# A change to a kernel

A Trainium2 kernel in raw Bass. Each change is traced through the code before it is run; then its result is given, and at the end why.

## The inputs

From the reference program:

~~~python
D_MODEL = 2048
BATCH = 1
SEQ = 256
DEPTH = 2
MIX_WIDTH = D_MODEL
EPS = 1e-6
LRU_WIDTH = MIX_WIDTH // 2
LRU_BLOCKS = 8
LRU_BLOCK_W = LRU_WIDTH // LRU_BLOCKS
CONV_W = 4
LRU_C = 8.0
MLSTM_WIDTH = MIX_WIDTH // 2
MLSTM_HEADS = 4
MLSTM_DV = MLSTM_WIDTH // MLSTM_HEADS
MLSTM_DK = MLSTM_DV // 2
MLSTM_QK = MLSTM_HEADS * MLSTM_DK
MLSTM_CHUNK = 128
AB_IN = 2 * LRU_WIDTH + 2 * MLSTM_QK + 2 * MLSTM_WIDTH + 2 * MLSTM_HEADS
SB_HEADS = 16
SB_HEAD_DIM = MIX_WIDTH // SB_HEADS
SB_BLOCK = 128
FFN_HIDDEN = ((8 * D_MODEL // 3 + 255) // 256) * 256
kernel_name = "hybrid_rglru_mlstm_stickbreaking_adaln"
_drawn_inputs = setup_inputs
def setup_inputs(seed: int = 0) -> dict:
    key = jax.random.key(seed)
    ks = jax.random.split(key, 24)
    f32 = jnp.float32
    ne, no = (DEPTH + 1) // 2, DEPTH // 2
    def nrm(k, shape, scale):
        return jax.random.normal(k, shape, f32) * scale
    u = jax.random.uniform(ks[13], (ne, LRU_WIDTH), f32, 0.9, 0.999)
    mlstm_gate_b = jnp.stack([nrm(ks[14], (ne, MLSTM_HEADS), 0.1),
                              jax.random.uniform(ks[15], (ne, MLSTM_HEADS), f32, 3.0, 6.0)], axis=1)
    return {
        "x": nrm(ks[0], (BATCH, SEQ, D_MODEL), 1.0),
        "c": nrm(ks[1], (BATCH, D_MODEL), 1.0),
        "ada_w": nrm(ks[2], (DEPTH, 2, D_MODEL, 3 * D_MODEL), 0.5 * D_MODEL ** -0.5),
        "ada_b": nrm(ks[3], (DEPTH, 2, 3 * D_MODEL), 0.02),
        "norm_g": 1.0 + nrm(ks[4], (DEPTH, 2, D_MODEL), 0.02),
        "final_g": 1.0 + nrm(ks[5], (D_MODEL,), 0.02),
        "ffn_w1": nrm(ks[6], (DEPTH, D_MODEL, FFN_HIDDEN), D_MODEL ** -0.5),
        "ffn_w3": nrm(ks[7], (DEPTH, D_MODEL, FFN_HIDDEN), D_MODEL ** -0.5),
        "ffn_w2": nrm(ks[8], (DEPTH, FFN_HIDDEN, D_MODEL), FFN_HIDDEN ** -0.5),
        "ab_w_in": nrm(ks[9], (ne, D_MODEL, AB_IN), D_MODEL ** -0.5),
        "ab_w_out": nrm(ks[10], (ne, MIX_WIDTH, D_MODEL), MIX_WIDTH ** -0.5),
        "lru_conv_w": nrm(ks[11], (ne, CONV_W, LRU_WIDTH), CONV_W ** -0.5),
        "lru_conv_b": nrm(ks[12], (ne, LRU_WIDTH), 0.02),
        "lru_gate_w": nrm(ks[16], (ne, 2, LRU_BLOCKS, LRU_BLOCK_W, LRU_BLOCK_W), LRU_BLOCK_W ** -0.5),
        "lru_gate_b": nrm(ks[17], (ne, 2, LRU_WIDTH), 0.02),
        "lru_lambda": jnp.log(u) - jnp.log1p(-u),
        "mlstm_gate_b": mlstm_gate_b,
        "mlstm_norm_g": 1.0 + nrm(ks[18], (ne, MLSTM_WIDTH), 0.02),
        "sb_w_qkv": nrm(ks[19], (no, D_MODEL, 3 * SB_HEADS * SB_HEAD_DIM), D_MODEL ** -0.5),
        "sb_w_out": nrm(ks[20], (no, SB_HEADS * SB_HEAD_DIM, D_MODEL), (SB_HEADS * SB_HEAD_DIM) ** -0.5),
    }
def setup_inputs(seed=0):
    import zlib
    import numpy as np
    out = dict(_drawn_inputs(seed))
    spreads = {}
    factors = {'norm_g': 4.498,
     'final_g': 7.544,
     'lru_conv_b': 8.0,
     'lru_gate_b': 8.0,
     'mlstm_norm_g': 27.36}
    for name, (base, spread) in spreads.items():
        noise = np.random.default_rng([zlib.crc32(name.encode()), seed]).standard_normal(out[name].shape)
        drawn = base * np.exp(spread * noise) if base else spread * noise
        out[name] = __import__('jax').numpy.asarray(drawn.astype(out[name].dtype))
    for name, factor in factors.items():
        out[name] = (out[name] * factor).astype(out[name].dtype)
    return out
~~~

## The kernel

This version passes the check below. Parts that the changes do not touch are left out, as marked.

~~~python
from contextlib import ExitStack
import concourse.bass as bass
from concourse import mybir
ALU = mybir.AluOpType
ACT = mybir.ActivationFunctionType
AX = mybir.AxisListType
F32 = mybir.dt.float32
F32R = mybir.dt.float32r
P = 128
T = 256
D = 2048
KT = D // P
# ... lines 13 to 15 left out
HM = 4
DK = 128
DV = 256
DH = 128
LT = 8
LRU_C = 8.0
GROUPS = [16, 16, 12]
CH = 4
HALF = D // 2
HK = KT // 2
NEVER = -1e30
CREDIT = 4
# ... lines 28 to 30 left out
FFN_BODIES = sum(UP) + DOWN * len(GROUPS)
IN0 = 0
OUT0 = IN0 + 10
FFN0 = OUT0 + DOWN
IN1 = FFN0 + FFN_BODIES
OUT1 = IN1 + 12
FFN1 = OUT1 + DOWN
# ... lines 38 to 43 stand in the diff
            body(i + first, kind, q, i + i0, i * (units // 2) + pair, units)
    def ffn(first, layer):
        up, down = f"up{layer}", f"down{layer}"
        def group(q, pair, units):
            b = q * (UP[0] + DOWN) + first
            with eng.Fori(0, UP[0]) as i:
                body(b + i, up, q, i, pair + i, units)
# ... lines 51 to 72 left out
    between("gelu", None)
    bodies(IN0 + 4, 2, "qk", 24, 4)
    bodies(IN0 + 6, 2, "v", 28, 4)
    between("gates", None)
    bodies(IN0 + 8, 2, "o", 32, 4)
    between("mlstm", None)
    bodies(OUT0, DOWN, "out0", 36, 2)
# ... lines 80 to 90 stand in the diff
    between("norm", 4)
def split_lead(n, s):
    return n + (s + 2) // CH, (s + 2) % CH
def bass_trunk(nc, xT, c_row, wts, ada, ada_b, norm_g, wgate, conv, lru_w, lru_b, lam, gate_b, mnorm_g, out):
    with ExitStack() as ctx:
        def sb(name, shape, dt=F32):
            return ctx.enter_context(nc.sbuf_tensor(name, shape, dt))
        def sem(name):
            return ctx.enter_context(nc.semaphore(name))
        ps = ctx.enter_context(nc.psum_tensor("ps", [P, 8, 512], F32))
        x = sb("x", [P, KT, T])
        hn = sb("hn", [P, KT, 2, T], F32R)
        mid = sb("mid", [P, KT, 2, T], F32R)
        raw = sb("raw", [P, CH, D])
        whigh = sb("whigh", [P, 4, HALF], F32R)
        wlow = sb("wlow", [P, 4, HALF], F32R)
        adaw = sb("adaw", [P, 2, D])
        cact = sb("cact", [P, D])
        work = sb("work", [P, 34, T])
# ... lines 110 to 116 left out
        ident = sb("ident", [P, P])
# ... lines 118 to 122 left out
        lamb = sb("lamb", [P, LT])
        lamt = sb("lamt", [P, 4, LT])
        lruc = sb("lruc", [P, 2, LT])
        mng = sb("mng", [P, 8])
        gb = sb("gb", [HM, 2])
        gtok = sb("gtok", [P, 2, 8])
        gcol = sb("gcol", [P, 2, HM])
# ... lines 130 to 136 stand in the diff
            silu_ready hidden_product hidden_high hidden_ready
# ... lines 138 to 152 stand in the diff
        def m_score(h):
            return flat(work[:, 27 + 2 * (h % 2):29 + 2 * (h % 2), :])
        def m_floor_row(h):
            return rstd[:, :] if h % 2 else work[:, 31, :]
        s_vtok = flat(work[:, 12:16, :]).rearrange("p (j n) -> p j n", j=2)
        def s_soft(w):
            return flat(work[:, 16 + 3 * w:19 + 3 * w, :]).rearrange("p (h n) -> p h n", h=2)
# ... lines 160 to 181 left out
        def _(sp):
            sp.dma_start(cact[:, :], c_row.to_broadcast([P, D])).then_inc(S["c_loaded"], 16)
            def body(n, kind, q, i, pair, units):
                for s in range(CH):
                    if units >= 0:
                        sp.wait_ge(S["low_ready"], n * 8 + 2 * s + 2)
                        sp.dma_start(raw[:, s, :], wts[bass.ds(n * CH + s + CH, 1), :, :].rearrange("a p n -> p (a n)"))\
                          .then_inc(weight_loaded[s], 16)
                    for u in range(s * units // CH, (s + 1) * units // CH):
                        sp.wait_ge(S["unit_done"], pair * 2 + u + 1)
                        sp.dma_start(adaw[:, u % 2, :], ada[bass.ds(pair * 2 + u, 1), :, :].rearrange("a p n -> p (a n)"))\
                          .then_inc(ada_loaded[u % 2], 16)
            def between(name, c):
                if name == "prologue":
                    for u in range(EARLY):
                        place, loaded, before = unit_place(u)
                        if before:
                            sp.wait_ge(S["unit_done"], u - 4 + 3)
                        sp.dma_start(place, ada[u, :, :]).then_inc(loaded, 16)
                        if u == 3:
                            for s in range(2):
                                sp.dma_start(raw[:, s, :], wts[s, :, :]).then_inc(weight_loaded[s], 16)
                        if u == 15:
                            sp.dma_start(x[:, :, :], xT).then_inc(S["x_loaded"], 16)
                    for s in range(2, CH):
                        sp.wait_ge(S["unit_done"], EARLY - CH + s + 3)
                        sp.dma_start(raw[:, s, :], wts[s, :, :]).then_inc(weight_loaded[s], 16)
                if name == "norm" and c == 4:
                    for j in range(4):
                        sp.wait_ge(S["final_ready"], 4 * j + 4)
                        sp.dma_start(out[:, 4 * j:4 * j + 4, :], x[:, 4 * j:4 * j + 4, :]).then_inc(S["stored"], 16)
                    sp.wait_ge(S["stored"], 64)
            run_stream(sp, body, between)
        @block.gpsimd
        def _(pool):
# ... lines 217 to 228 left out
            def squares(norm):
                if norm:
                    pool.wait_ge(S["variance_ready"], norm)
                    pool.wait_ge(S["chunks_evicted"], LAST_UPDATE[norm] * CH + 1 + CREDIT)
# ... lines 233 to 235 left out
                with pool.Fori(0, KT) as m:
                    xm = x[:, bass.ds(m, 1), :].rearrange("p a t -> p (a t)")
                    if norm:
                        pool.wait_ge(S["chunks_evicted"], m + LAST_UPDATE[norm] * CH + 1 + CREDIT)
                    pool.wait_ge(S["square_step"], m * 2 + 33 * norm + 1)
                    pool.tensor_tensor(square, xm, xm, ALU.mult).then_inc(S["square_step"], 1)
                    pool.wait_ge(S["square_step"], m * 2 + 33 * norm + 2)
                    pool.tensor_tensor(squares_sum, squares_sum, square, ALU.add).then_inc(S["square_step"], 1)
# ... lines 244 to 250 stand in the diff
                            for block in (slice(0, P), slice(T, T + P)):
                                m = s_soft(w)[:, h, block]
                                pool.affine_select(out=m, in_=m, compare_op=ALU.is_gt, fill=0.0, base=0,
                                                   pattern=[[1, P]], channel_multiplier=-1).then_inc(S["s_masked"], 1)
            between("norm", 0)
# ... lines 256 to 262 stand in the diff
        def _(act):
            def split(n, s):
                act.wait_ge(weight_loaded[s], weight_count(n, s))
                for h in range(2):
                    act.wait_ge(S["halves_multiplied"], n * 8 + 2 * s + h + 1)
                    act.activation(whigh[:, (2 * s + h) % 4, :], raw[:, s, h * HALF:(h + 1) * HALF], ACT.Copy)\
                       .then_inc(S["high_ready"], 1)
            def body(n, kind, q, i, pair, units):
# ... lines 271 to 276 stand in the diff
            def norm(i):
                act.wait_ge(S["variance_ready"], i + 1)
                act.wait_ge(S["consts_ready"], 5)
                if i:
                    act.wait_ge(S["hn_ready"], KT * i)
                act.activation(rstd[:, :], ps[:, 7, 0:T], ACT.Sqrt, scale=1.0 / D, bias=epsb[:, 0:1]).then_inc(S["std_ready"], 1)
                if i < 4:
                    for k in range(KT):
                        act.wait_ge(S["scaled_ready"], KT * i + k + 1)
                        act.activation(hn[:, k, 0, :], work[:, k, :], ACT.Identity, bias=mod_vec(3 * i)[:, k:k + 1])\
                           .then_inc(S["hn_high_ready"], 1)
            def between(name, c):
                if name == "start":
                    for k, (dst, src) in enumerate(((gains[:, :, :], norm_g), (mod[:, :], ada_b), (wg_raw[:, :, :], wgate),
                                                    (convw[:, :, :], conv), (lrub[:, :, :], lru_b), (lamb[:, :], lam),
                                                    (gb[:, :], gate_b), (mng[:, :], mnorm_g))):
                        act.dma_start(dst, src).then_inc(S["small_loaded"], 16)
                    act.dma_start(flat(GW), lru_w).then_inc(S["lru_w_loaded"], 16)
# ... lines 295 to 297 left out
                    act.activation(wg[:, :, 0, :], wg_raw[:, :, :], ACT.Copy).then_inc(S["gate_w_high"], 1)
                    act.wait_ge(S["lam_abs"], 1)
                    act.activation(lamt[:, 1, :], lamt[:, 0, :], ACT.Exp, scale=-1.0).then_inc(S["lam_exp"], 1)
# ... lines 301 to 305 left out
                elif name == "lru":
                    act.wait_ge(S["lam_ready"], 1)
                    for n in range(LT):
# ... lines 309 to 312 left out
                        act.activation(bank[:, T:2 * T], bank[:, T:2 * T], ACT.Tanh, scale=0.5,
                                       bias=lrub[:, 1, n:n + 1])
                        act.wait_ge(S["act_chain"], 2 * n + 1)
                        act.activation(XA[:, n, :], W8[:, n, :], ACT.Exp, scale=lruc[:, 0, n:n + 1],
                                       bias=lruc[:, 0, n:n + 1]).then_inc(S["act_chain"], 1)
                        act.wait_ge(S["act_chain"], 2 * n + 2)
                        act.activation(W8[:, n, :], W8[:, n, :], ACT.Tanh, scale=lruc[:, 1, n:n + 1],
# ... lines 320 to 331 stand in the diff
                    act.activation(row(2), row(2), ACT.Ln, bias=ones[0:HM, 0:1]).then_inc(S["forget_log"], 1)
                elif name == "mlstm":
                    def squared(h):
                        den = ps[:, 2, (h % 2) * T:(h % 2) * T + T]
# ... lines 336 to 338 left out
                        act.activation(m_score(h), work[:, h:h + 5:4, :], ACT.Square).then_inc(S["m_squared"], 1)
# ... lines 340 to 352 left out
                    squared(HM - 1)
                    act.activation(flat(XC), flat(XC), ACT.Tanh, scale=0.5).then_inc(S["o_ready"], 1)
                    act.wait_ge(S["m_meansq"], HM)
                    act.activation(work[:, 24:28, :], ps[:, 3:8:4, :], ACT.Sqrt, scale=1.0 / DV, bias=epsb[:, 0:1])\
# ... lines 357 to 380 stand in the diff
            links = [0]
            def link(ins):
                links[0] += 1
                ins.then_inc(S["dve_chain"], 1)
                dve.wait_ge(S["dve_chain"], links[0])
            def split(n, s):
                for h in range(2):
                    dve.wait_ge(S["high_ready"], n * 8 + 2 * s + h + 1)
                    half = (2 * s + h) % 4
                    dve.tensor_tensor(wlow[:, half, :], raw[:, s, h * HALF:(h + 1) * HALF], whigh[:, half, :].bitcast(F32),
                                      ALU.subtract).then_inc(S["low_ready"], 1)
            def add_unit(place, u, first):
                if u == 0 and first is not None:
                    dve.wait_ge(S["mod_added"], first)
                dve.tensor_tensor_reduce(out=place, in0=place, in1=cact[:, :], scale=1.0, scalar=0.0, op0=ALU.mult,
                                         op1=ALU.add, accum_out=dots[:, u:u + 1]).then_inc(S["unit_done"], 1)
            def add_to_mod(first, units):
                dve.wait_ge(S["unit_done"], first + units + 2)
                columns = mod[:, bass.ds(first, units)]
                dve.tensor_tensor(columns, columns, dots[:, 0:units], ALU.add).then_inc(S["mod_added"], units)
# ... lines 401 to 406 left out
            def sum_halves(dst, s):
                dve.tensor_reduce(dst, halves_sum(s), AX.X, ALU.add).then_inc(S["chunks_evicted"], 1)
            def update_x(n, s, kind, q, i):
# ... lines 410 to 414 left out
                tmp = work[:, 8 + s, :]
                xm = x[:, m, :].rearrange("p a t -> p (a t)")
                dve.scalar_tensor_tensor(tmp, ps[:, s, 0:T], gate, xm, ALU.mult, ALU.add).then_inc(S["half_added"], 1)
                dve.wait_ge(S["half_added"], count + 1)
                dve.scalar_tensor_tensor(xm, ps[:, s, T:2 * T], gate, tmp, ALU.mult, ALU.add).then_inc(S["chunks_evicted"], 1)
            def body(n, kind, q, i, pair, units):
                for s in range(CH):
# ... lines 422 to 430 stand in the diff
                            sum_halves(work[:, j, :], s)
                            units_of(pair, units, s)
                        else:
                            layer = int(kind[2])
                            tile = i * 2 + j
                            count = q * GROUPS[0] + i * 2 + (layer * FT + j)
                            sum_halves(work[:, 4 + j, :], s)
                            units_of(pair, units, s)
                            dve.wait_ge(S["silu_ready"], count + 1)
                            dve.wait_ge(S["chunks_evicted"], n * CH + s + 1 + CREDIT)
                            dve.tensor_tensor(work[:, 6 + j, :], work[:, 2 + j, :], work[:, 4 + j, :], ALU.mult)\
                               .then_inc(S["hidden_product"], 1)
                            dve.wait_ge(S["hidden_product"], count + 1)
                            high = mid[:, bass.ds(tile, 1), 0, :].rearrange("p a t -> p (a t)")
                            low = mid[:, bass.ds(tile, 1), 1, :].rearrange("p a t -> p (a t)")
                            dve.tensor_copy(high, work[:, 6 + j, :]).then_inc(S["hidden_high"], 1)
                            dve.wait_ge(S["hidden_high"], count + 1)
                            dve.tensor_tensor(low, work[:, 6 + j, :], high.bitcast(F32), ALU.subtract).then_inc(S["hidden_ready"], 1)
                    else:
                        update_x(n, s, kind.replace("short", ""), q, i)
                    if kind[:2] != "up":
                        units_of(pair, units, s)
                if units > 0:
                    add_to_mod(pair * 2, units)
            def norm(i):
# ... lines 456 to 462 left out
                if i == 4:
                    for k in range(KT):
                        dve.scalar_tensor_tensor(x[:, k, :], x[:, k, :], gains[:, 4, k:k + 1], rstd[:, :],
                                                 ALU.mult, ALU.mult).then_inc(S["final_ready"], 1)
                    return
                dve.wait_ge(S["slope_ready"], i + 1)
                def low(k):
                    dve.wait_ge(S["hn_high_ready"], KT * i + k + 1)
                    dve.scalar_tensor_tensor(hn[:, k, 1, :], work[:, k, :], mod_vec(3 * i)[:, k:k + 1],
                                             hn[:, k, 0, :].bitcast(F32), ALU.add, ALU.subtract).then_inc(S["hn_ready"], 1)
                for k in range(KT):
                    dve.scalar_tensor_tensor(work[:, k, :], x[:, k, :], slope[:, k:k + 1], rstd[:, :], ALU.mult, ALU.mult)\
                       .then_inc(S["scaled_ready"], 1)
                    if k:
                        low(k - 1)
                low(KT - 1)
            def between(name, c):
# ... lines 480 to 485 stand in the diff
                    dve.tensor_tensor(wg[:, :, 1, :], wg_raw[:, :, :], wg[:, :, 0, :].bitcast(F32), ALU.subtract)\
                       .then_inc(S["gate_w_ready"], 1)
                    dve.tensor_scalar(lrub[:, :, :], lrub[:, :, :], 0.5, None, ALU.mult)
                    dve.tensor_scalar(mng[:, :], mng[:, :], 0.5, None, ALU.mult)
                    dve.wait_ge(S["lam_exp"], 1)
                    e, t, s, s2 = lamt[:, 1, :], lamt[:, 2, :], lamt[:, 0, :], lamt[:, 3, :]
                    link(dve.tensor_scalar(t, e, 2.0, None, ALU.add))
# ... lines 493 to 502 left out
                    dve.tensor_scalar(lruc[:, 1, :], t, -LRU_C / 2, None, ALU.mult).then_inc(S["lam_ready"], 1)
# ... lines 504 to 516 left out
                elif name == "lru":
                    dve.wait_ge(S["chunks_evicted"], (IN0 + 2) * CH + CREDIT)
                    for n in range(LT):
                        link(dve.tensor_scalar(XC[:, n, :], XA[:, n, :], convw[:, n, 3:4], convw[:, n, 4:5], ALU.mult, ALU.add))
                        for back in (1, 2, 3):
                            ins = dve.scalar_tensor_tensor(XC[:, n, back:T], XA[:, n, 0:T - back], convw[:, n, 3 - back:4 - back],
# ... lines 523 to 525 left out
                        ins.then_inc(S["conv_ready"], 1)
                    for n in range(LT):
                        bank = ps[:, 4 + n % 2, :]
                        dve.wait_ge(S["lru_a_ready"], n + 1)
                        dve.wait_ge(S["conv_ready"], LT)
# ... lines 531 to 536 left out
                    dve.wait_ge(S["lru_in_gated"], LT)
                    link(dve.scalar_tensor_tensor(flat(XC), flat(W8), 0.5, flat(XC), ALU.mult, ALU.mult))
                    for n in range(LT):
                        dve.tensor_tensor_scan(W8[:, n, :], XA[:, n, :], XC[:, n, :], 0.0, ALU.mult, ALU.add)\
                           .then_inc(S["lru_state"], 1)
                    dve.wait_ge(S["lru_state"], LT)
                elif name == "gelu":
                    dve.wait_ge(S["gelu_ready"], 1)
                    link(dve.tensor_tensor(flat(W8), flat(W8), flat(XC), ALU.mult))
                    link(dve.tensor_copy(mid[:, 0:8, 0, :], W8[:, :, :]))
                    dve.tensor_tensor(mid[:, 0:8, 1, :], W8[:, :, :], mid[:, 0:8, 0, :].bitcast(F32), ALU.subtract)\
                       .then_inc(S["mixer_low"], 1)
                    dve.wait_ge(S["mixer_low"], 1)
                elif name == "gates":
                    dve.wait_ge(S["gates_summed"], 1)
                    for j in range(2):
# ... lines 553 to 560 stand in the diff
                    link(dve.tensor_scalar(row(0), ps[0:HM, 4, T:2 * T], gb[:, 1:2], None, ALU.add))
                    dve.scalar_tensor_tensor(row(1), row(0), -1.0, row(0), ALU.mult, ALU.max).then_inc(S["forget_abs"], 1)
                    link(dve.tensor_scalar(row(0), row(0), 0.0, None, ALU.min))
                    dve.wait_ge(S["forget_log"], 1)
                    link(dve.tensor_tensor(row(0), row(0), row(2), ALU.subtract))
                    dve.wait_ge(S["consts_ready"], 5)
                    link(dve.tensor_tensor_scan(row(2), row(0), row(4), 0.0, ALU.add, ALU.add))
# ... lines 568 to 574 left out
                elif name == "mlstm":
                    def scored(h):
# ... lines 577 to 579 left out
                        dve.scalar_tensor_tensor(m_score(h)[:, 0:T + P], ps[:, 6, 0:T + P], float(DK) ** -0.5,
                                                 m_weight(h)[:, 0:T + P], ALU.mult, ALU.mult).then_inc(S["m_scored"], 1)
# ... lines 582 to 598 left out
                    for v in range(2):
                        o = XC[:, v:8:2, :]
                        ins = dve.scalar_tensor_tensor(o, o, 1.0, work[:, 4 * v:4 * v + 4, :], ALU.add, ALU.mult)
                    link(ins)
                    dve.wait_ge(S["m_roots"], 1)
                    link(dve.reciprocal(flat(work[:, 24:28, :]), flat(work[:, 24:28, :])))
                    for j in range(8):
                        dve.scalar_tensor_tensor(XC[:, j, :], XC[:, j, :], mng[:, j:j + 1], work[:, 24 + j // 2, :],
                                                 ALU.mult, ALU.mult).then_inc(S["m_out"], 1)
# ... lines 608 to 631 stand in the diff
                    pe.wait_ge(S["chunks_evicted"], n * CH + s + 1)
                    for h in range(2):
                        pe.wait_ge(S["low_ready"], n * 8 + 2 * s + h + 1)
                        half = (2 * s + h) % 4
                        for k in range(min(HK, kts - h * HK)):
                            kk = h * HK + k
                            if kind[:4] == "down":
# ... lines 639 to 644 stand in the diff
                            w = slice(k * P, k * P + P)
                            pe.matmul(ps[:, s, :], whigh[:, half, w], src[:, kk, :, :], start=kk == 0, stop=False,
                                      skip_group_check=True)
                            ins = pe.matmul(ps[:, s, T:2 * T], wlow[:, half, w], src[:, kk, 0, :], start=False,
                                            stop=kk == kts - 1, skip_group_check=True)
                        ins.then_inc(S["halves_multiplied"], 1)
            def between(name, c):
                if name == "start":
                    pe.sem_inc(S["halves_multiplied"], CREDIT)
# ... lines 654 to 666 left out
                elif name == "gates":
                    pe.wait_ge(S["gate_w_ready"], 1)
                    pe.wait_ge(S["lru_root_in"], LT)
                    for j in range(2):
                        for k in range(KT):
                            tok = slice(j * P, j * P + P)
                            pe.matmul(ps[:, 5, 16 * j:16 * j + 16], hn[:, k, 0, tok], wg[:, k, :, :], start=k == 0, stop=False,
                                      skip_group_check=True)
# ... lines 675 to 685 stand in the diff
                            ins = pe.matmul(ps[0:HM, 4, which * T + j * P:which * T + j * P + P], gtok[:, j, HM * which:HM * which + HM],
                                            ident[:, :], start=True, stop=True)
                    ins.then_inc(S["gate_rows"], 1)
                    pe.wait_ge(S["decay_rows"], 1)
# ... lines 690 to 697 stand in the diff
                    def head_row(h):
                        return ident[0:HM, h:h + 1].to_broadcast([HM, P])
                    def scores(h):
                        if h:
# ... lines 702 to 715 left out
                    def products(h):
# ... lines 717 to 720 left out
                        for v in range(2):
                            col = h * DV + v * P
                            ins = causal(ps[:, h % 2, v * T:v * T + T], [t[:, col:col + P] for t in vtok], m_score(h))
                        ins.then_inc(S["m_products"], 1)
                    def meansq(h):
                        pe.wait_ge(S["m_squared"], h + 1)
                        pe.wait_ge(S["m_floor"], h // 2 * 2 + 2)
                        dst = ps[:, 3 + 4 * (h // 2), (h % 2) * T:(h % 2) * T + T]
# ... lines 729 to 735 left out
                    for h in range(2, HM):
                        scores(h)
                        meansq(h - 2)
                        products(h - 1)
                    meansq(2)
                    products(3)
# ... lines 742 to 755 stand in the diff
                            pe.matmul(ps[:, 4 + h, 0:T], k[:, 0:P], q, start=True, stop=False, skip_group_check=True)
# ... lines 757 to 764 stand in the diff
                            pe.matmul(z[:, 0:T], tri[:, :], soft[:, 0:T], start=False, stop=False, skip_group_check=True)
                            pe.matmul(z[:, P:T], minus[:, :], soft[:, T:T + P], start=False, stop=False, skip_group_check=True)
                            pe.matmul(z[:, T:T + P], tri[:, :], soft[:, T:T + P], start=False, stop=False, skip_group_check=True)
# ... lines 768 to 785 stand in the diff
    import numpy as np
    import concourse.bacc as bacc
    from concourse.bass_utils import run_bass_kernel_spmd as run
    def chunks(w):
        k, n = w.shape
        return w.reshape(k // P, P, n // P, P).transpose(2, 1, 0, 3).reshape(n // P, P, k)
    x, ada_w, w_in = np.asarray(x), np.asarray(ada_w), np.asarray(ab_w_in)[0]
# ... lines 793 to 795 left out
    def put(c):
        wts[at[0]:at[0] + c.shape[0], :, :c.shape[2]] = c
        at[0] += c.shape[0]
    def put_ffn(layer):
        first = 0
        for n in GROUPS:
            cols = slice(first * P, (first + n) * P)
# ... lines 803 to 816 stand in the diff
        a = np.asarray(a).reshape(lead, -1, P)
        return np.ascontiguousarray(a.transpose(2, 0, 1))
    data = {
        "xT": np.ascontiguousarray(x[0].T.reshape(KT, P, T).transpose(1, 0, 2)),
        "c_row": np.asarray(c).reshape(1, D),
        "wts": wts,
        "ada": np.ascontiguousarray(ada_w.reshape(4, D, 3 * D).transpose(0, 2, 1)).reshape(12 * KT, P, D),
# ... lines 824 to 841 left out
~~~

## The check

Each version is built for the chip and then run in the instruction-level simulator with its race detector on. The run must end, and the outputs must be finite and agree with the reference within bounds. A version can fail by a data race, a semaphore race, a deadlock, NaN or inf, wrong values, a read of memory that it has not written, or a refusal by the build. The simulator fills memory that was never written with NaN and refuses most reads of bytes that still belong to an earlier tile.

## Change 1, to the kernel above

~~~diff
--- before.py
+++ after.py
@@ -38,6 +38,9 @@
 BODIES = FFN1 + FFN_BODIES
 LAST_UPDATE = [None, OUT0, FFN0 + FFN_BODIES - DOWN, OUT1, BODIES - DOWN]
 UPDATES = {"out0": 0, "down0": KT, "out1": KT * 4, "down1": KT * 5}
+STORED = {"x_branch": (0, 4, 0, 4, 1.0), "y_branch": (8, 4, 8, 4, 1.0), "qk": (0, 4, 16, 4, 1.0),
+          "o": (8, 4, 24, 4, 1.0), "q": (0, 0, 32, 8, float(DH) ** -0.5), "k": (4, 0, 36, 8, 1.0)}
+TOKENS = ("v", "vs")
 def run_stream(eng, body, between):
     def bodies(first, count, kind, pair=0, units=0, q=0, i0=0):
         with eng.Fori(0, count) as i:
@@ -80,11 +83,20 @@
     between("norm", 1)
     ffn(FFN0, 0)
     between("norm", 2)
-    with eng.Fori(0, 4) as g:
-        b = g * 3 + IN1
-        for j, kind in enumerate(("q", "k", "vs")):
-            body(b + j, kind, 0, 0, g * 3 + (72 + j), 2)
-        between("attend", g)
+    body(IN1, "q", 0, 0, 72, 2)
+    with eng.Fori(0, 3) as g:
+        b = g * 3 + (IN1 + 1)
+        body(b, "k", 0, g, g * 3 + 73, 2)
+        between("scores", g)
+        body(b + 1, "vs", 0, g, g * 3 + 74, 2)
+        between("sums", g)
+        body(b + 2, "q", 0, g + 1, g * 3 + 75, 2)
+        between("values", g)
+    body(IN1 + 10, "k", 0, 3, 82, 2)
+    between("scores", 3)
+    body(IN1 + 11, "vs", 0, 3, 83, 2)
+    between("sums", 3)
+    between("values", 3)
     bodies(OUT1, DOWN, "out1", 84, 2)
     between("norm", 3)
     ffn(FFN1, 1)
@@ -130,7 +142,7 @@
         weight_loaded = [sem(f"weight_loaded{s}") for s in range(CH)]
         ada_loaded = [sem(f"ada_loaded{s}") for s in range(2)]
         names = """c_loaded x_loaded small_loaded lru_w_loaded stored
-            high_ready low_ready halves_multiplied chunks_evicted half_added
+            high_ready low_ready halves_multiplied chunks_evicted half_added half_stored
             unit_done mod_added c_ready consts_ready
             square_step variance_ready std_ready rstd_ready slope_ready scaled_ready
             hn_high_ready hn_ready final_ready
@@ -138,15 +150,17 @@
             gate_w_high gate_w_ready lam_abs lam_exp lam_ready
             conv_ready lru_gates_ready lru_a_ready lru_in_gated lru_root_in lru_roots lru_state gelu_ready
             mixer_low
-            gates_summed gate_tokens gate_rows v_turned v_token_a v_token_b forget_abs forget_exp forget_log
+            gates_summed gate_tokens gate_rows forget_abs forget_exp forget_log
             decay_rows gate_cols gate_cols_read m_scores_raw m_weights m_floor m_scored m_products m_den_abs m_normed
             m_squared m_meansq m_roots m_rstd o_ready m_out m_high
-            s_v_turned s_v_token s_q_scaled s_scores s_abs s_exp1 s_log s_softplus s_masked s_logits s_probs
+            s_scores s_abs s_exp1 s_log s_softplus s_masked s_logits s_probs
             s_out s_high s_low dve_chain act_chain pool_chain""".split()
         S = {n: sem(n) for n in names}
         XA, XC, GW, W8 = (work[:, i:i + 8, :] for i in (0, 8, 16, 24))
         def flat(ap):
             return ap.rearrange("p a t -> p (a t)")
+        def work_tile(i):
+            return flat(work[:, bass.ds(i, 1), :])
         vtok = [flat(work[:, 16 + 4 * j:20 + 4 * j, :]) for j in range(2)]
         def m_weight(h):
             return flat(work[:, 24:27, :])[:, (h % 2) * (T + P):(h % 2 + 1) * (T + P)]
@@ -244,7 +258,7 @@
             def between(name, c):
                 if name == "norm":
                     squares(c)
-                elif name == "attend":
+                elif name == "scores":
                     for w in range(2):
                         pool.wait_ge(S["s_softplus"], c * 2 + w + 1)
                         for h in range(2):
@@ -256,7 +270,7 @@
             between("norm", 1)
             between("norm", 2)
             for g in range(4):
-                between("attend", g)
+                between("scores", g)
             between("norm", 3)
             between("norm", 4)
         @block.scalar
@@ -271,6 +285,11 @@
                 for s in range(CH):
                     if units >= 0 or s < 2:
                         split(*split_lead(n, s))
+                    if kind in STORED:
+                        first, tiles, number, numbers, factor = STORED[kind]
+                        act.wait_ge(S["halves_multiplied"], n * 8 + 2 * s + 2 + CREDIT)
+                        act.activation(work_tile(i * tiles + (first + s)), ps[:, s, T:2 * T], ACT.Copy, scale=factor)\
+                           .then_inc(S["half_stored"], 1)
                     if kind[:2] == "up" and s % 2:
                         act.wait_ge(S["chunks_evicted"], n * CH + s + CREDIT)
                         act.activation(work[:, 2 + s // 2, :], work[:, s // 2, :], ACT.Silu).then_inc(S["silu_ready"], 1)
@@ -320,12 +339,11 @@
                                        bias=lruc[:, 1, n:n + 1]).then_inc(S["lru_a_ready"], 1)
                     act.wait_ge(S["lru_root_in"], LT)
                     act.activation(flat(W8), flat(W8), ACT.Sqrt).then_inc(S["lru_roots"], 1)
+                    act.wait_ge(S["lru_state"], LT)
                 elif name == "gelu":
                     act.wait_ge(S["chunks_evicted"], (IN0 + 4) * CH + CREDIT)
                     act.activation(flat(XC), flat(XC), ACT.Gelu_apprx_tanh).then_inc(S["gelu_ready"], 1)
                 elif name == "gates":
-                    act.wait_ge(S["v_turned"], 1)
-                    act.activation(vtok[0], ps[:, 0:2, :], ACT.Copy).then_inc(S["v_token_a"], 1)
                     act.wait_ge(S["forget_abs"], 1)
                     act.activation(row(2), row(1), ACT.Exp, scale=-1.0).then_inc(S["forget_exp"], 1)
                     act.wait_ge(S["forget_exp"], 1)
@@ -357,24 +375,23 @@
                        .then_inc(S["m_roots"], 1)
                     act.wait_ge(S["m_out"], 8)
                     act.activation(mid[:, 8:16, 0, :], XC[:, :, :], ACT.Copy).then_inc(S["m_high"], 1)
-                elif name == "attend":
-                    g = c
-                    act.wait_ge(S["s_v_turned"], g + 1)
-                    act.activation(s_vtok, ps[:, 0:2, :], ACT.Copy).then_inc(S["s_v_token"], 1)
+                elif name == "scores":
                     for w in range(2):
-                        act.wait_ge(S["s_scores"], g * 2 + w + 1)
+                        act.wait_ge(S["s_scores"], c * 2 + w + 1)
                         act.activation(s_tmp(w), ps[:, 4 + 2 * w:6 + 2 * w, 0:T + P], ACT.Abs).then_inc(S["s_abs"], 1)
-                        act.wait_ge(S["s_abs"], g * 2 + w + 1)
+                        act.wait_ge(S["s_abs"], c * 2 + w + 1)
                         act.activation(s_tmp(w), s_tmp(w), ACT.Exp, scale=-1.0).then_inc(S["s_exp1"], 1)
-                        act.wait_ge(S["s_exp1"], g * 2 + w + 1)
+                        act.wait_ge(S["s_exp1"], c * 2 + w + 1)
                         act.activation(s_tmp(w), s_tmp(w), ACT.Ln, bias=ones[:, 0:1]).then_inc(S["s_log"], 1)
+                elif name == "sums":
                     for w in range(2):
-                        act.wait_ge(S["s_logits"], g * 2 + w + 1)
+                        act.wait_ge(S["s_logits"], c * 2 + w + 1)
                         act.activation(s_tmp(w), ps[:, 4 + 2 * w:6 + 2 * w, 0:T + P], ACT.Exp).then_inc(S["s_probs"], 1)
+                elif name == "values":
                     for w in range(2):
-                        act.wait_ge(S["s_out"], g * 2 + w + 1)
-                        act.activation(mid[:, bass.ds(g * 4 + 2 * w, 2), 0, :], ps[:, 2 + w, :].rearrange("p (h t) -> p h t", h=2),
-                                       ACT.Copy).then_inc(S["s_high"], 1)
+                        act.wait_ge(S["s_out"], c * 2 + w + 1)
+                        act.activation(mid[:, bass.ds(c * 4 + 2 * w, 2), 0, :],
+                                       ps[:, 4 + 2 * w, :].rearrange("p (h t) -> p h t", h=2), ACT.Copy).then_inc(S["s_high"], 1)
             run_stream(act, body, between)
         @block.vector
         def _(dve):
@@ -422,9 +439,19 @@
                     if units >= 0 or s < 2:
                         split(*split_lead(n, s))
                     dve.wait_ge(S["halves_multiplied"], n * 8 + 2 * s + 2 + CREDIT)
-                    base = {"x_branch": 0, "y_branch": 8, "qk": 0, "v": 8, "o": 8, "q": 0, "k": 4, "vs": 8}
-                    if kind in base:
-                        sum_halves(work[:, bass.ds(i * CH + base[kind] + s, 1), :].rearrange("p a t -> p (a t)"), s)
+                    if kind in STORED:
+                        first, tiles, number, numbers, factor = STORED[kind]
+                        dst = work_tile(i * tiles + (first + s))
+                        dve.wait_ge(S["half_stored"], i * numbers + (number + s + 1))
+                        dve.scalar_tensor_tensor(dst, ps[:, s, 0:T], factor, dst, ALU.mult, ALU.add).then_inc(S["chunks_evicted"], 1)
+                    elif kind in TOKENS:
+                        if s < 2:
+                            dve.wait_ge(S["chunks_evicted"], n * CH + s + CREDIT)
+                            dve.sem_inc(S["chunks_evicted"], 1)
+                        elif s == 3:
+                            for j in range(2):
+                                dst = s_vtok[:, j, :] if kind == "vs" else vtok[j][:, bass.ds(i * 512, 512)]
+                                dve.tensor_copy(dst, ps[:, 2 + j, :]).then_inc(S["chunks_evicted"], 1)
                     elif kind[:2] == "up":
                         j = s // 2
                         if s % 2 == 0:
@@ -480,6 +507,7 @@
                 if name == "start":
                     dve.sem_inc(S["unit_done"], 2)
                     dve.sem_inc(S["chunks_evicted"], CREDIT)
+                    dve.sem_inc(S["s_low"], 2)
                     dve.wait_ge(S["small_loaded"], 16 * 8)
                     dve.scalar_tensor_tensor(lamt[:, 0, :], lamb[:, :], -1.0, lamb[:, :], ALU.mult, ALU.max).then_inc(S["lam_abs"], 1)
                     dve.wait_ge(S["gate_w_high"], 1)
@@ -553,8 +581,6 @@
                         ins = dve.tensor_reduce(gtok[:, j, :], ps[:, 5, 16 * j:16 * j + 16].rearrange("p (h t) -> p t h", h=2),
                                                 AX.X, ALU.add)
                     ins.then_inc(S["gate_tokens"], 1)
-                    dve.wait_ge(S["v_turned"], 1)
-                    dve.tensor_copy(vtok[1], ps[:, 2:4, :]).then_inc(S["v_token_b"], 1)
                     dve.wait_ge(S["gate_rows"], 1)
                     dve.tensor_scalar(row(3), ps[0:HM, 4, 0:T], gb[:, 0:1], None, ALU.add)
                     dve.memset(row(4), 0.0)
@@ -608,24 +634,39 @@
                     dve.wait_ge(S["m_high"], 1)
                     dve.tensor_tensor(mid[:, 8:16, 1, :], XC[:, :, :], mid[:, 8:16, 0, :].bitcast(F32), ALU.subtract)\
                        .then_inc(S["mixer_low"], 1)
-                elif name == "attend":
-                    g = c
-                    q4 = flat(work[:, 0:4, :])
-                    dve.wait_ge(S["chunks_evicted"], (g * 3 + IN1 + 3) * CH + CREDIT)
-                    dve.tensor_scalar(q4, q4, float(DH) ** -0.5, None, ALU.mult).then_inc(S["s_q_scaled"], 1)
+                elif name == "scores":
                     for w in range(2):
                         z = ps[:, 4 + 2 * w:6 + 2 * w, 0:T + P]
-                        dve.wait_ge(S["s_log"], g * 2 + w + 1)
+                        dve.wait_ge(S["s_log"], c * 2 + w + 1)
                         dve.scalar_tensor_tensor(s_soft(w), z, 0.0, s_tmp(w), ALU.max, ALU.add).then_inc(S["s_softplus"], 1)
+                elif name == "values":
                     for w in range(2):
-                        dve.wait_ge(S["s_high"], g * 2 + w + 1)
-                        m = mid[:, bass.ds(g * 4 + 2 * w, 2), :, :]
-                        dve.tensor_tensor(m[:, :, 1, :], ps[:, 2 + w, :].rearrange("p (h t) -> p h t", h=2),
+                        dve.wait_ge(S["s_high"], c * 2 + w + 1)
+                        m = mid[:, bass.ds(c * 4 + 2 * w, 2), :, :]
+                        dve.tensor_tensor(m[:, :, 1, :], ps[:, 4 + 2 * w, :].rearrange("p (h t) -> p h t", h=2),
                                           m[:, :, 0, :].bitcast(F32), ALU.subtract).then_inc(S["s_low"], 1)
             run_stream(dve, body, between)
         @block.tensor
         def _(pe):
+            def tokens_body(n, kind):
+                for s in range(CH):
+                    for h in range(2):
+                        pe.wait_ge(S["low_ready"], n * 8 + 2 * s + h + 1)
+                        half = (2 * s + h) % 4
+                        for j in range(2):
+                            tok = slice(j * P, j * P + P)
+                            if s == 0 and h == 0:
+                                pe.wait_ge(S["chunks_evicted"], n * CH + 3 + j)
+                            for k in range(2):
+                                kk = 4 * s + 2 * h + k
+                                w = slice(k * 512, k * 512 + 512)
+                                for first, a, b in ((kk == 0, 0, whigh), (False, 0, wlow), (False, 1, whigh)):
+                                    ins = pe.matmul(ps[:, 2 + j, :], hn[:, kk, a, tok], b[:, half, w], start=first,
+                                                    stop=kk == KT - 1 and a == 1, skip_group_check=True)
+                        ins.then_inc(S["halves_multiplied"], 1)
             def body(n, kind, q, i, pair, units):
+                if kind in TOKENS:
+                    return tokens_body(n, kind)
                 src = mid if kind[:3] in ("out", "dow") else hn
                 kts = GROUPS[2] if "short" in kind else KT
                 for s in range(CH):
@@ -639,6 +680,9 @@
                                 if kk >= kts - 4 or kk % 4 == 0:
                                     first = q * GROUPS[0] + int(kind[4]) * FT
                                     pe.wait_ge(S["hidden_ready"], first + (kk + 1 if kk >= kts - 4 else kk + 4))
+                            elif kind == "out1":
+                                if s == 0 and kk in (12, 14):
+                                    pe.wait_ge(S["s_low"], 6 + (kk - 12) // 2 + 1 + 2)
                             elif kind[:3] != "out" and s == 0:
                                 norm = {"up0": 1, "q": 2, "k": 2, "vs": 2, "up1": 3}.get(kind, 0)
                                 pe.wait_ge(S["hn_ready"], KT * norm + kk + 1)
@@ -675,11 +719,6 @@
                             ins = pe.matmul(ps[:, 5, 16 * j + 8:16 * j + 16], hn[:, k, 1, tok], wg[:, k, 0, :], start=False,
                                             stop=k == KT - 1, skip_group_check=True)
                     ins.then_inc(S["gates_summed"], 1)
-                    pe.wait_ge(S["chunks_evicted"], (IN0 + 8) * CH + CREDIT)
-                    for j in range(2):
-                        for v in range(8):
-                            ins = pe.transpose(ps[:, 2 * j + v // 4, (v % 4) * P:(v % 4) * P + P], XC[:, v, j * P:j * P + P], ident[:, :])
-                    ins.then_inc(S["v_turned"], 1)
                     pe.wait_ge(S["gate_tokens"], 1)
                     for which in range(2):
                         for j in range(2):
@@ -690,8 +729,6 @@
                     for j in range(2):
                         ins = pe.matmul(ps[:, 6, HM * j:HM * j + HM], row(5)[:, j * P:j * P + P], ident[0:HM, 0:HM], start=True, stop=True)
                     ins.then_inc(S["gate_cols"], 1)
-                    pe.wait_ge(S["v_token_a"], 1)
-                    pe.wait_ge(S["v_token_b"], 1)
                 elif name == "mlstm":
                     pe.wait_ge(S["chunks_evicted"], (IN0 + 10) * CH + CREDIT)
                     pe.wait_ge(S["gate_cols_read"], 1)
@@ -742,14 +779,9 @@
                     meansq(3)
                     pe.wait_ge(S["m_roots"], 1)
                     pe.wait_ge(S["mixer_low"], 2)
-                elif name == "attend":
-                    g = c
-                    pe.wait_ge(S["chunks_evicted"], (g * 3 + IN1 + 3) * CH + CREDIT)
-                    for j in range(2):
-                        for h in range(4):
-                            ins = pe.transpose(ps[:, j, h * P:h * P + P], work[:, 8 + h, j * P:j * P + P], ident[:, :])
-                    ins.then_inc(S["s_v_turned"], 1)
-                    pe.wait_ge(S["s_q_scaled"], g + 1)
+                elif name == "scores":
+                    pe.wait_ge(S["chunks_evicted"], (c * 3 + (IN1 + 2)) * CH + CREDIT)
+                    pe.wait_ge(S["s_low"], c * 2 + 2)
                     for w in range(2):
                         for h in (2 * w, 2 * w + 1):
                             q, k = work[:, h, :], work[:, 4 + h, :]
@@ -757,8 +789,9 @@
                             ins = pe.matmul(ps[:, 4 + h, T:T + P], k[:, P:T], q[:, P:T], start=False, stop=False,
                                             skip_group_check=True)
                         ins.then_inc(S["s_scores"], 1)
+                elif name == "sums":
                     for w in range(2):
-                        pe.wait_ge(S["s_masked"], (g * 2 + w) * 4 + 4)
+                        pe.wait_ge(S["s_masked"], (c * 2 + w) * 4 + 4)
                         for h in range(2):
                             z = ps[:, 4 + 2 * w + h, :]
                             soft = s_soft(w)[:, h, :]
@@ -768,18 +801,18 @@
                             for block in (slice(0, P), slice(T, T + P)):
                                 ins = pe.matmul(z[:, block], ident[:, :], shut[:, 1, :], start=False, stop=True, skip_group_check=True)
                         ins.then_inc(S["s_logits"], 1)
-                    pe.wait_ge(S["s_v_token"], g + 1)
+                elif name == "values":
+                    pe.wait_ge(S["chunks_evicted"], (c * 3 + (IN1 + 3)) * CH + CREDIT)
                     for w in range(2):
-                        pe.wait_ge(S["s_probs"], g * 2 + w + 1)
+                        pe.wait_ge(S["s_probs"], c * 2 + w + 1)
                         for h in range(2):
-                            dst = ps[:, 2 + w, h * T:h * T + T]
+                            dst = ps[:, 4 + 2 * w, h * T:h * T + T]
                             probs = s_tmp(w)[:, h, :]
                             col = (2 * w + h) * P
                             pe.matmul(dst, s_vtok[:, 0, col:col + P], probs[:, 0:T], start=True, stop=False, skip_group_check=True)
                             ins = pe.matmul(dst[:, P:T], s_vtok[:, 1, col:col + P], probs[:, T:T + P], start=False, stop=True,
                                             skip_group_check=True)
                         ins.then_inc(S["s_out"], 1)
-                    pe.wait_ge(S["s_low"], g * 2 + 2)
             run_stream(pe, body, between)
 def kernel(x, c, ada_w, ada_b, norm_g, final_g, ffn_w1, ffn_w3, ffn_w2, ab_w_in, ab_w_out, lru_conv_w, lru_conv_b,
            lru_gate_w, lru_gate_b, lru_lambda, mlstm_gate_b, mlstm_norm_g, sb_w_qkv, sb_w_out):
@@ -803,14 +836,18 @@
             put(np.stack([chunks(w1[layer][:, cols]), chunks(w3[layer][:, cols])], axis=1).reshape(2 * n, P, D))
             put(chunks(w2[layer][cols]))
             first += n
-    xa, ya, q, k, v, o = np.split(w_in[:, :5120], [1024, 2048, 2560, 3072, 4096], axis=1)
-    put(chunks(w_in[:, :5120]))
+    def token_chunks(w):
+        k, n = w.shape
+        return w.reshape(k // 512, 4, P, n // 512, 512).transpose(3, 0, 2, 1, 4).reshape(n * k // (P * D), P, D)
+    put(chunks(w_in[:, :3072]))
+    put(token_chunks(w_in[:, 3072:4096]))
+    put(chunks(w_in[:, 4096:5120]))
     put(chunks(np.asarray(ab_w_out)[0]))
     put_ffn(0)
     qkv = np.asarray(sb_w_qkv)[0]
     for g in range(4):
-        for j in range(3):
-            put(chunks(qkv[:, j * D + g * 512:j * D + g * 512 + 512]))
+        for j, layout in enumerate((chunks, chunks, token_chunks)):
+            put(layout(qkv[:, j * D + g * 512:j * D + g * 512 + 512]))
     put(chunks(np.asarray(sb_w_out)[0]))
     put_ffn(1)
     def cols(a, lead):
~~~

### Trace

1. The diff, hunk by hunk.
 - `STORED` and `TOKENS` tables: work tile, tiles per trip, count of `half_stored`, factor.
 - `run_stream`: the attention loop is re-pipelined as q0, then k/scores/vs/sums/next q/values.
 - Semaphores: `half_stored` added; `v_turned`, `v_token_a/b`, `s_v_turned`, `s_v_token`, `s_q_scaled` dropped; `work_tile` added.
 - Pool: "attend" becomes "scores".
 - ACT: body copies `ps[:, s, T:2T]` into work; "lru" gains a `lru_state` wait; "gates" loses the vtok copy; "attend" is split in three.
 - DVE: STORED and TOKENS evictions; `s_low` seeded with 2; gates copy and q scaling removed.
 - PE: `tokens_body` in banks 2 and 3; `out1` waits on `s_low`; transposes removed; values move to banks 4 and 6.
 - Host: `token_chunks` for both v weights.

2. Body numbers and ada pairs. q0 is IN1, pair 72. In the loop k, vs, q are IN1+1+3g, IN1+2+3g, IN1+3+3g with pairs 73, 74, 75 plus 3g. Trip g=2 ends with q at IN1+9, pair 81. The tail is k at IN1+10, pair 82, and vs at IN1+11, pair 83; OUT1 starts at pair 84. No number is skipped. The host puts q, k, v per group, the same order.

3. `half_stored` counts. x_branch, two trips: 1..8; y_branch 9..16; qk 17..24; o 25..32. q0: 33..36; k0: 37..40; q1 with i=1: 8+32+1=41..44; k3 with i=3: 24+36+1=61..64. ACT increments once per s in program order, so DVE's `i * numbers + (number + s + 1)` is exactly that count. ACT alone increments it.

4. Does one eviction collide in PSUM? ACT waits `halves_multiplied` >= `n*8+2s+2+CREDIT`, the end of bank s. DVE reads the bank only after `half_stored`, so the two readers do not overlap. DVE increments `chunks_evicted`; PE overwrites bank s only after `n*CH+s+1`. The values agree: ACT writes factor times the second half, DVE adds factor times the first. One PSUM input and one SBUF input are legal for the VectorE instruction.

5. Does ACT now overwrite work tiles too early?
 - x_branch, tiles 0..7: PE at s=0 waits `hn_ready` for all 16 tiles, and DVE's `low` reads end there, before `halves_multiplied`.
 - y_branch, tiles 8..15 (XC): the lru scans read XC and XA. ACT's new `act.wait_ge(S["lru_state"], LT)` covers both, so qk into XA is covered too.
 - o, tiles 8..15: gelu's DVE reads are linked and precede qk's evictions on DVE; PE waits those evictions before later bodies, and ACT waits PE.
 - q_{g+1}, tiles 0..3: scores g precede it on PE, and the Trainium skill's TensorE page says matmuls complete in program order, so `halves_multiplied` follows the reads. k in tiles 4..7 is the same.
 These orders hold.

6. `tokens_body`. At s=0, h=0 PE waits `n*CH+3+j`: with credit 4 and n earlier bodies, 4n+3 means the preceding bank 2 is evicted and 4n+4 bank 3. `kk = 4s+2h+k` runs 0,1 ... 6,7 ... 14,15. start is set only at kk=0's first product; stop only at kk=15, a=1. Each j has its own bank, so no `first_mm` clears another group's bits. Each matmul has 512 columns, one bank. It increments `halves_multiplied` twice per s, 8 per body, after both j have read the half.

7. `hn_ready` is not waited in `tokens_body`. Can hn be unfinished? v follows x_branch and vs follows q0, both of which waited all 16 tiles on PE. Closed.

8. Token eviction counts. For s=0 DVE waits `n*4+4` then `sem_inc` to 4n+5; s=1 waits 4n+5, to 4n+6. A sequencer increment can overtake an engine's instruction, but the wait demands all earlier increments. s=3 adds 4n+7 and 4n+8 on the two copies, after all eight halves. Next body's bank 0 waits 4n+5: bank 0 was not written by tokens and its preceding eviction came first. Bank 2 waits 4n+7, the first copy. No early release.

9. Token weights. `reshape(4, 4, P, n/512, 512).transpose(3,0,2,1,4)` gives chunk nb*4+kb with columns kk4*512+c. PE reads half h at k*512, which is kk4=2h+k, kb=s. For v, n=1024 gives 8 chunks and i is nb, matching `bass.ds(i * 512, 512)`. For vs it is 4 chunks. The host slices 0:3072, 3072:4096, 4096:5120 leave the order intact.

10. Removed waits. mlstm's `vtok` readiness now rests on `chunks_evicted` >= (IN0+10)*CH+CREDIT, which includes both v bodies. `vtok` lies in tiles 16..23, GW's place; DVE reaches v only after lru's gate results, which follow PE's reads of GW. The helper `row` is in left-out lines, but vtok and rows 0..5 were already alive together in the old gates.

11. Attention waits. scores c waits (c*3+IN1+2)*CH+CREDIT: for c=0, q0 and k0; for c=3, bodies through IN1+10. values c waits through IN1+2+3c, the vs body. vs writes tiles 12..15 after the preceding values' matmuls on PE. `s_low` is seeded 2, so scores c needs c groups evicted: 2, 4, 6, 8. That protects banks 4 and 6 from the preceding values' readers.

12. Values in bank 4+2w: can they overlap the Exp reader? PE waits `s_probs` for w, whose Exp read both banks of that pair. h=1's start clears bits in the bank after h=0's two matmuls are done, and the data stays. `s_high` orders ACT before DVE.

13. `out1`: kk=12 waits 6+0+1+2=9, kk=14 waits 10. Seed plus eight increments is 10, and 9 is group 3, w=0, tiles 12 and 13. Tiles 0..11 are covered by scores 3's wait for 8. All PE reads at s>0 follow.

14. Can the pipeline lock? PE at "sums" needs `s_masked`, which needs DVE softplus, which needs ACT Log in "scores", all before vs on each queue. "values" needs Exp from "sums", before q on ACT. ACT's store needs the same half count as its split with lead 2. DVE's `values` 3 precedes `out1`, and out1's first two slots are split during the final vs body. No cycle appears.

15. The riskiest new access is ACT's write of XC and XA straight from PSUM, closed by the `lru_state` wait; next is values reusing score banks, closed by `s_probs` and seeded `s_low`. What remains is left-out helpers, `units_of` taking an integer pair and `weight_count` an integer n, for unrolled bodies. The forecast is a pass.

Verdict before the run: it passes the check (chance of passing: 86 in 100).

### Result

The version passed the check.

## Why change 1 passed

A near version failed with a data race:

~~~text
RaceCondition: Single-core race (core 0)
READ(work) without proper synchronization with prior op WRITE(work) which is DVE instruction #1552, but this READ is only synchronized with DVE instructions through #1545.
Prior Instruction I-6293 : DVE TensorCopy wait:S[halves_multiplied]>=484 out=[dt.float32@work_set+3072:[[8704, 128], [1, 512]]] in=[dt.float32@ps_set+1024:[[4096, 128], [1, 512]]]  update:S[chunks_evicted]++1
[cut]
~~~

From that version to this one:

~~~diff
--- before.py
+++ after.py
@@ -803,4 +803,5 @@
                         ins.then_inc(S["s_logits"], 1)
                 elif name == "values":
+                    pe.wait_ge(S["chunks_evicted"], (c * 3 + (IN1 + 3)) * CH + CREDIT)
                     for w in range(2):
                         pe.wait_ge(S["s_probs"], c * 2 + w + 1)
~~~

The easiest place to break was the last group's `values`. The `vs` body leaves its tokens in `s_vtok` by `dve.tensor_copy(dst, ps[:, 2 + j, :])`, and PE reads `s_vtok` as the stationary operand.

In groups 0 to 2 a `q` body stands between `vs` and `values`. Its PE wait `n*CH + s + 1` at s=2 and s=3 needs both copies first. Group 3 runs `vs`, `sums`, `values` with no body between, and the wait on `s_probs` says nothing of DVE's copies. The only order is `pe.wait_ge(S["chunks_evicted"], (c * 3 + (IN1 + 3)) * CH + CREDIT)`, the count after body IN1+2+3c, whose copies are its last two increments.

The near version lacks exactly this line. Its message names a DVE TensorCopy from `ps` into `work_set+3072`; 3072/256 is tile 12, the first half of `s_vtok`. Its wait 484 equals 8n+2·3+2+4, so n is 59, which is likely IN1+11, the last `vs` body; the sizes that fix IN1 are partly left out. The reader is not named beyond a read of `work`; it is likely a group 3 `values` matmul.

The rule that a read must be ordered after the write comes from the message.

On a chip. No chip run of this version is shown, and a pass in the simulator leaves that open.

The trace in hindsight. Step 11 decided it: "values c waits through IN1+2+3c, the vs body" is the line that the near version lacks. The trace did not see that only group 3 depends on it, and step 15 ranked other accesses as riskiest.



Step 10 rested on left-out lines for `row` and the `vtok` neighbours, and step 15 left `units_of` and `weight_count` open. The pass settles these for the simulator: the unrolled bodies with plain numbers build and run, and no race was reported on those tiles.

To carry over. When a loop is software-pipelined with an unrolled tail, check each consumer in the tail for a wait on its own producer, since in the loop trips an intervening body's wait may have ordered them by accident.
